# A change to a kernel

A Trainium2 kernel in Tile. Each change is traced through the code before it is run; then its result is given, and at the end why.

## The inputs

From the reference program:

~~~python
D_MODEL = 1024
BATCH = 1
SEQ = 256
DEPTH = 2
CHUNK = 64
N_MIXERS = 3
ALPHA = (2.0 * DEPTH) ** 0.25
BETA = (8.0 * DEPTH) ** -0.25
LN_EPS = 1e-5
RMS_EPS = 1e-6
SC_WIDTH = 3
MLA_HEADS = 8
QK_NOPE = 128
QK_ROPE = 64
V_HEAD = 128
Q_LORA = 3 * D_MODEL // 8
KV_LORA = D_MODEL // 4
ROPE_THETA = 10000.0
Q_BLOCK = 128
CONF_WIDTH = 31
D_FF = 4 * D_MODEL
N_A = len(range(0, DEPTH, N_MIXERS))
N_B = len(range(1, DEPTH, N_MIXERS))
N_C = len(range(2, DEPTH, N_MIXERS))
DEPTH_2 = 1
LEFT_CHUNKS = 8
BAND = LEFT_CHUNKS + 1
EPS = 1e-5
D_FF_2 = 2816
SSD_HEADS = 16
SSD_HEAD_DIM = 64
SSD_INNER = SSD_HEADS * SSD_HEAD_DIM
SSD_GROUPS = 2
SSD_STATE = 128
CONV_WIDTH = 4
CONV_DIM = SSD_INNER + 2 * SSD_GROUPS * SSD_STATE
ATT_HEADS = 8
ATT_HEAD_DIM = 64
ATT_INNER = ATT_HEADS * ATT_HEAD_DIM
MAX_REL = 256
MIX_WIDTH = SSD_INNER + ATT_INNER
PROJ_DIM = SSD_INNER + CONV_DIM + SSD_HEADS + 3 * ATT_INNER
_drawn_inputs = setup_inputs
def setup_inputs(seed=0):
    out = dict(first_inputs(seed))
    for name, value in second_inputs(seed + 1).items():
        if name != "x":
            out[name + "_2"] = value
    return out
def setup_inputs(seed=0):
    import zlib
    import numpy as np
    out = dict(_drawn_inputs(seed))
    spreads = {}
    factors = {'mla_g_q': 8.0,
     'mla_g_kv': 8.0,
     'ffn1_norm_2': 5.394,
     'mix_norm_2': 2.936,
     'conv_b_2': 15.315,
     'ssd_norm_2': 27.529,
     'rel_bias_2': 26.563,
     'ffn2_norm_2': 23.028,
     'final_norm_2': 22.773,
     'd_skip_2': 46.108}
    for name, (base, spread) in spreads.items():
        noise = np.random.default_rng([zlib.crc32(name.encode()), seed]).standard_normal(out[name].shape)
        drawn = base * np.exp(spread * noise) if base else spread * noise
        out[name] = __import__('jax').numpy.asarray(drawn.astype(out[name].dtype))
    for name, factor in factors.items():
        out[name] = (out[name] * factor).astype(out[name].dtype)
    return out
~~~

## The kernel

This version passes the check below. Parts that the changes do not touch are left out, as marked.

~~~python
from contextlib import ExitStack, nullcontext
import concourse.bass as bass
import concourse.tile as tile
from concourse import mybir
from concourse._compat import with_exitstack
from concourse.masks import make_identity
F32 = mybir.dt.float32
F32R = mybir.dt.float32r
BF16 = mybir.dt.bfloat16
AF = mybir.ActivationFunctionType
ALU = mybir.AluOpType
AX = mybir.AxisListType
ENG = mybir.EngineType
P = 128
D = 1024
S = 256
ALPHA = 4.0 ** 0.25
LN_EPS = 1e-5
MLA_EPS = 1e-6
RMS_EPS = 1e-5
D_FF = 4096
D_FF_2 = 2816
# ... lines 23 to 29 stand in the diff
W_BUFS = 11
WORK_BUFS = 36
BC_BUFS = 3
ALL = ("sc", "mlp0", "mla", "mlp1", "ffn1", "hyb", "ffn2")
def bank_heads(hh, b):
    return list(range(b, 8, 2)) if hh == 0 else [4 * (b // 2) + b % 2 + i for i in (0, 2)]
class Feat:
    def __init__(self, core, n):
        self.n = n
        m = (n + 1) // 2
        self.h = [core.work(F32R, "fh") for _ in range(m)]
        self.l = [core.work(F32R, "fl") for _ in range(m)]
    def full(self, k):
        s = slice((k % 2) * S, (k % 2) * S + S)
        return self.h[k // 2][:, s], self.l[k // 2][:, s]
    def half(self, k, hh):
        a = (k % 2) * S + hh * P
        return self.h[k // 2][:, a:a + P], self.l[k // 2][:, a:a + P]
    def pair(self, t, hh):
        s = slice(hh * P, hh * P + P)
        return (self.h[t].rearrange("p (c s) -> p c s", c=2)[:, :, s],
                self.l[t].rearrange("p (c s) -> p c s", c=2)[:, :, s])
class Wide:
    def __init__(self, core, n):
        self.n = n
        self.t = [core.work(F32R, "fx") for _ in range(n)]
# ... lines 56 to 59 left out
    def half(self, k, hh):
        a = hh * P
        return self.t[k][:, a:a + P], self.t[k][:, S + a:S + a + P]
class Core:
    def __init__(self, ctx, tc, t, out, phases):
# ... lines 65 to 68 left out
        self.const = pool("const", 1)
# ... lines 70 to 74 left out
        self.smallp = pool("small", 28)
        self.psp = pool("ps", 8, space=bass.MemoryType.PSUM)
        self.ident = self.const.tile([P, P], F32, tag="ident", name="ident")
        make_identity(nc, self.ident)
        self.nhalf = self.const.tile([P, 1], F32, tag="nhalf", name="nhalf")
        nc.vector.memset(self.nhalf, -0.5)
        self.x = [self.const.tile([P, D], F32, tag=f"x{i}", name=f"x{i}") for i in range(2)]
# ... lines 82 to 86 left out
        self.xT = None
        self.trq = []
        self.normq = []
    def work(self, dt=F32, name="wk"):
        return self.workp.tile([P, 512], dt, tag="work", name=name)
    def ps(self, name="ps"):
        return self.psp.tile([P, 512], F32, tag="ps", name=name)
    def small(self, n=16, name="sm", dt=F32):
        return self.smallp.tile([P, 32], dt, tag="small", name=name)[:, :n]
    def bc(self, src, n=D, name="bc"):
        t = self.bcp.tile([P, D], F32, tag="bc", name=name)
        self.nc.sync.dma_start(out=t[:, :n], in_=src.partition_broadcast(P))
# ... lines 99 to 107 left out
    def dma_ahead(self):
        while self.n_dma < len(self.plan) and self.n_dma < self.n_split + RAW_BUFS:
            src, nk, nn = self.plan[self.n_dma][:3]
            r = self.rawp.tile([P, SUB], F32, tag="raw", name="raw")
            if len(self.plan[self.n_dma]) > 3:
                self.nc.sync.dma_start(out=r.rearrange("p (b k n) -> p b k n", b=2, k=nk), in_=src)
            else:
                self.nc.sync.dma_start(out=r[:, :nk * nn].rearrange("p (k n) -> p k n", k=nk), in_=src)
            self.raw[self.n_dma] = r
            self.n_dma += 1
    def pump(self, n=99):
        nc = self.nc
        self.dma_ahead()
        while n > 0 and self.n_split < len(self.plan) and self.n_split < self.n_rel + W_BUFS:
            i = self.n_split
            _, nk, nn = self.plan[i][:3]
# ... lines 124 to 127 left out
            with self.tc.issue_after(self.gate[i]) if i in self.gate else nullcontext():
                nc.scalar.copy(h[:, :m], r[:, :m])
            nc.vector.tensor_tensor(out=l[:, :m], in0=r[:, :m], in1=h[:, :m].bitcast(F32), op=ALU.subtract)
# ... lines 131 to 149 left out
    def wcol(self, ps, xT, ws, c0):
        mm = self.nc.tensor.matmul
        parts = [(w[0][:, k, c0:c0 + P], w[1][:, k, c0:c0 + P]) for w in ws for k in range(w[0].shape[1])]
        for k, w in enumerate(parts):
            x = xT.full(k)
            mm(ps, lhsT=w[0], rhs=x[0], start=k == 0, stop=False)
            mm(ps, lhsT=w[0], rhs=x[1], start=False, stop=False)
        for k, w in enumerate(parts):
            mm(ps, lhsT=w[1], rhs=xT.full(k)[0], start=False, stop=k == len(parts) - 1)
    def wblock(self, ps, xT, ws, c0=0):
        for c in range(2):
            self.wcol(ps[:, c * S:(c + 1) * S], xT, ws, c0 + c * P)
    def wide(self, out, ws, c0):
        mm = self.nc.tensor.matmul
        xT, ps = self.xT, self.ps("wd")
        parts = [(w[0][:, k, c0:c0 + P], w[1][:, k, c0:c0 + P]) for w in ws for k in range(w[0].shape[1])]
        for k, w in enumerate(parts):
            mm(ps, lhsT=w[0], rhs=xT.both(k), start=k == 0, stop=False)
        for k, w in enumerate(parts):
            mm(ps[:, :S], lhsT=w[1], rhs=xT.full(k)[0], start=False, stop=k == len(parts) - 1)
        self.nc.scalar.copy(out, ps[:, S:])
        self.nc.vector.tensor_tensor(out=out, in0=ps[:, :S], in1=out, op=ALU.add)
# ... lines 172 to 176 left out
    def xblock(self, ps, xT, hh, ws):
        parts = [(w[0][:, k], w[1][:, k]) for w in ws for k in range(w[0].shape[1])]
        for k, w in enumerate(parts):
            self.mmx(ps, xT.half(k, hh), w, k == 0, k == len(parts) - 1)
    def xwide(self, ps, xT, hh, ws, k0):
        out = ps.rearrange("p (b n) -> p b n", b=2)
        for i in range(4):
            w = ws[i // 2]
            self.mmx(out, xT.half(k0 + i, hh), (w[0][:, i % 2], w[1][:, i % 2]), k0 + i == 0, k0 + i == 7)
# ... lines 186 to 189 left out
    def split_to(self, src, h, l):
        self.nc.scalar.copy(h, src)
        self.nc.vector.tensor_tensor(out=l, in0=src, in1=h.bitcast(F32), op=ALU.subtract)
    def split_pairs(self, ps, m, feat, t0, hh):
        to = []
        if isinstance(feat, Wide):
            for i in range(m):
                h, l = feat.half(2 * t0 + i, hh)
                to.append((ps[:, i * P:(i + 1) * P], h, l))
            m = 0
        for i in range(0, m, 2):
            j = min(2, m - i)
            h, l = feat.pair(t0 + i // 2, hh)
            to.append((ps[:, i * P:(i + j) * P].rearrange("p (c s) -> p c s", c=j), h[:, :j], l[:, :j]))
        for src, h, l in to:
            self.nc.scalar.copy(h, src)
        for src, h, l in to:
            self.nc.vector.tensor_tensor(out=l, in0=src, in1=h.bitcast(F32), op=ALU.subtract)
    def transpose_split(self, src, feat, k0, hh, n):
        for g in range(0, n, 4):
            m = min(4, n - g)
            ps = self.ps("tp")
            for i in range(m):
                self.nc.tensor.transpose(ps[:, i * P:(i + 1) * P], src[g + i], self.ident)
            self.split_pairs(ps, m, feat, (k0 + g) // 2, hh)
    def silu_ahead(self, src):
        self.nc.scalar.activation(self.small(1, "sa"), src[:, :1], AF.Silu)
    def later(self, f):
        self.trq.append(f)
# ... lines 219 to 226 left out
    def rstd(self, var, eps, var2=None, name="rstd"):
        r = self.small(1, name)
        if var2 is None:
            self.nc.vector.tensor_scalar(out=r, in0=var, scalar1=eps, scalar2=None, op0=ALU.add)
        else:
            self.nc.vector.scalar_tensor_tensor(out=r, in0=var, scalar=eps, in1=var2, op0=ALU.add, op1=ALU.add)
        self.nc.gpsimd.tensor_tensor(out=r, in0=r, in1=self.nhalf, op=ALU.pow)
        return r
    def layer_norm(self, hh, acc, g, b):
        nc, x = self.nc, self.x[hh]
        st = self.small(12, "bn")
        for n in range(2):
            s = slice(n * 512, n * 512 + 512)
            nc.vector.scalar_tensor_tensor(out=x[:, s], in0=x[:, s], scalar=ALPHA, in1=acc[n], op0=ALU.mult, op1=ALU.add)
            nc.vector.bn_stats(st[:, n * 6:n * 6 + 6], x[:, s])
        mv = self.small(2, "mv")
        nc.vector.bn_aggr(mv, st)
        r = self.rstd(mv[:, 1:2], LN_EPS)
        for n in range(2):
            s = slice(n * 512, n * 512 + 512)
            nc.vector.scalar_tensor_tensor(out=x[:, s], in0=x[:, s], scalar=mv[:, 0:1], in1=g[:, s], op0=ALU.subtract, op1=ALU.mult)
            last = nc.vector.scalar_tensor_tensor(out=x[:, s], in0=x[:, s], scalar=r, in1=b[:, s], op0=ALU.mult, op1=ALU.add)
        self.norm_end = last.ins
    def new_xT(self):
        self.xT = Wide(self, 8)
    def x_to_T(self, hh, src=None):
        src = src or [self.x[hh][:, k * P:(k + 1) * P] for k in range(8)]
        xT = self.xT
        self.transpose_split(src, xT, 0, hh, 8)
    def rms(self, hh, g, eps=RMS_EPS):
        nc, x = self.nc, self.x[hh]
        ss = self.small(2, "ss")
        hs = [self.work(name="rh") for _ in range(2)]
        for n in range(2):
            nc.scalar.activation(hs[n], x[:, n * 512:n * 512 + 512], AF.Square, scale=1.0 / 32.0, accum_out=ss[:, n:n + 1])
        r = self.rstd(ss[:, 0:1], eps, ss[:, 1:2])
        for n in range(2):
            s = slice(n * 512, n * 512 + 512)
            nc.vector.scalar_tensor_tensor(out=hs[n], in0=x[:, s], scalar=r, in1=g[:, s], op0=ALU.mult, op1=ALU.mult)
        self.last_h = hs
        return [hs[k // 4][:, (k % 4) * P:(k % 4 + 1) * P] for k in range(8)]
    def residual(self, hh, acc, c):
        nc, x = self.nc, self.x[hh]
        for n in range(2):
            s = slice(n * 512, n * 512 + 512)
            nc.vector.scalar_tensor_tensor(out=x[:, s], in0=acc[n], scalar=c, in1=x[:, s], op0=ALU.mult, op1=ALU.add)
    def prepare(self, hh):
        if self.next_gain is None:
            self.normq.append(lambda: self.x_to_T(hh))
        else:
            hs = self.rms(hh, self.g)
            self.normq.append(lambda: self.x_to_T(hh, hs))
    def out_chunk(self, acc, yT, k, hh, wt, first, last, ns=(0, 1)):
        for n in ns:
            s = slice(n * 512, n * 512 + 512)
            self.mmx(acc[n], yT.half(k, hh), (wt[0][:, 0, s], wt[1][:, 0, s]), first, last)
# ... lines 283 to 285 left out
        p = []
        for b in range(4):
            for o in (1, 2, 0):
                p += [self.packed(self.t["sc_w_in"][0, (o * D + b * S) // P + c], 8) for c in range(2)]
        return p + [self.w("sc_w_out", k, 1, 0, D) for k in range(8)]
    def start_sc(self):
        nc = self.nc
        src, nk, nn = self.plan[0]
        raw = self.rawp.tile([P, SUB], F32, tag="raw", name="raw")
        wh = self.whp.tile([P, SUB], F32R, tag="wh", name="wh")
# ... lines 296 to 312 stand in the diff
        self.new_xT()
        xT = self.xT
        def hi(n):
            nc.scalar.copy(h[:, half[n]], r[:, half[n]])
        def lo(n):
# ... lines 318 to 329 stand in the diff
        self.raw.pop(0)
        self.wt[0] = (h, l)
        self.n_split = 1
        self.dma_ahead()
    def sc(self, fin):
        nc, xT = self.nc, self.xT
        cw = self.const.tile([P, 3, 8], F32, tag="sccw", name="sccw")
        nc.sync.dma_start(out=cw, in_=self.t["sc_conv_w"])
        vT = Feat(self, 8)
        for b in range(4):
            for o in range(3):
# ... lines 341 to 346 left out
                elif o == 1:
                    u = self.work(name="u")
                    nc.vector.tensor_tensor(out=u, in0=c_sb, in1=g, op=ALU.mult)
                    v = self.work(name="v")
                    for c in range(2):
                        ct = 2 * b + c
                        uc, vc = u[:, c * S:(c + 1) * S], v[:, c * S:(c + 1) * S]
                        nc.scalar.activation(vc, uc, AF.Copy, scale=cw[:, 2, ct:ct + 1])
                        for j in (1, 2):
                            nc.vector.scalar_tensor_tensor(out=vc[:, j:], in0=uc[:, :S - j], scalar=cw[:, 2 - j, ct:ct + 1],
                                                           in1=vc[:, j:], op0=ALU.mult, op1=ALU.add)
                else:
                    y = self.work(name="y")
                    nc.vector.tensor_tensor(out=y, in0=v, in1=g, op=ALU.mult)
# ... lines 361 to 366 left out
    def constants(self):
        nc, const = self.nc, self.const
# ... lines 369 to 372 left out
        self.wdt = const.tile([P, 8, 32], F32R, tag="wdt", name="wdt")
        self.split_to(wdt, self.wdt[:, :, :16], self.wdt[:, :, 16:])
        self.par = const.tile([P, 3, 16], F32, tag="ssdp", name="ssdp")
        for i, n in enumerate(("dt_bias_2", "a_log_2", "d_skip_2")):
            nc.sync.dma_start(out=self.par[:, i, :], in_=self.t[n][0].partition_broadcast(P))
        self.cw = const.tile([P, 5, 12], F32, tag="cw2", name="cw2")
        nc.sync.dma_start(out=self.cw[:, :4, :], in_=self.t["conv_w_2"])
        nc.sync.dma_start(out=self.cw[:, 4, :], in_=self.t["conv_b_2"])
        self.fcol = const.tile([P, 2, 8], F32, tag="fcol", name="fcol")
        for i in range(2):
            nc.vector.tensor_copy(self.fcol[64 * i:64 * i + 64, 0, :], self.par[64 * i:64 * i + 64, 2, i::2])
        self.one = const.tile([P, 1], F32, tag="one", name="one")
        nc.vector.memset(self.one, 1.0)
        self.tri = const.tile([P, P], F32, tag="tri", name="tri")
# ... lines 387 to 394 stand in the diff
        gq, gkv = pt[:, :384], pt[:, 384:640]
        rt = pt[:, 640:].rearrange("p (h c r) -> p h c r", h=2, c=2)
        nc.sync.dma_start(out=gq, in_=self.t["mla_g_q"][0].partition_broadcast(P))
        nc.sync.dma_start(out=gkv, in_=self.t["mla_g_kv"][0].partition_broadcast(P))
        nc.sync.dma_start(out=rt, in_=self.t["c_rope"].rearrange("(h p) c r -> p h c r", p=P))
        self.mla_par = gq, gkv, rt
    def tail(self, acc, items, first, fin, flush_at):
        ws = self.take(len(items))
        self.load_norm()
        m = len(items) - 1
        for i, (f, k) in enumerate(items):
# ... lines 406 to 410 left out
        for i, (f, k) in enumerate(items):
# ... lines 412 to 417 left out
    def last_half(self, acc, items, ws, coef):
# ... lines 419 to 421 left out
        ss = self.small(4, "ss")
        sq, y = [[self.work(name=n) for _ in range(2)] for n in ("sq", "y")]
        parts = ((0, 512, 0, 512, acc[0], False), (512, S, 512, 512, acc[1], False), (768, S, 768, S, last, True))
        for j, (c, n, rc, rn, ps, start) in enumerate(parts):
            s = slice(c, c + n)
            for i, (f, k) in enumerate(items):
                self.mmx(ps[:, :n], f.half(k, 1), (ws[i][0][:, 0, s], ws[i][1][:, 0, s]), start and i == 0, i == m)
            r = slice(rc, rc + rn)
            nc.vector.scalar_tensor_tensor(out=x[:, r], in0=ps[:, :rn], scalar=coef, in1=x[:, r], op0=ALU.mult, op1=ALU.add)
            o = slice(c % 512, c % 512 + n)
            nc.scalar.activation(sq[c // 512][:, o], x[:, s], AF.Square, scale=1.0 / 32.0, accum_out=ss[:, j:j + 1])
            nc.vector.tensor_tensor(out=y[c // 512][:, o], in0=x[:, s], in1=g[:, s], op=ALU.mult)
            if j == 1:
                nc.vector.tensor_tensor(out=ss[:, 3:4], in0=ss[:, 0:1], in1=ss[:, 1:2], op=ALU.add)
        r = self.rstd(ss[:, 2:3], RMS_EPS, ss[:, 3:4])
        nc.vector.tensor_scalar(out=y[1], in0=y[1], scalar1=r, scalar2=None, op0=ALU.mult)
        nc.scalar.activation(y[0], y[0], AF.Copy, scale=r)
# ... lines 439 to 442 left out
    def mlp_order(self, nb, head, tail):
        o = []
        if head < nb:
            o.append(("a", head))
        na = head + 1
        for j in range(nb - tail):
            o.append(("b", j))
            if j >= head - 1 and na < nb:
                o.append(("a", na))
                na += 1
        while na < nb:
            o.append(("a", na))
# ... lines 455 to 463 left out
    def relu2(self, ps, n=512):
        nc = self.nc
        r = self.work(name="r")
        nc.scalar.activation(r[:, :n], ps[:, :n], AF.Relu)
# ... lines 468 to 470 left out
    def head_T(self, src, hT, j0, hh):
        def tr():
            tp = self.ps("tp")
            for i in range(4):
                self.nc.tensor.transpose(tp[:, i * P:(i + 1) * P], src[:, i * P:(i + 1) * P], self.ident)
            to = [(tp[:, i * S:(i + 1) * S].rearrange("p (c s) -> p c s", c=2), *hT[j0 + i].pair(0, hh)) for i in range(2)]
            for part, h, l in to:
                self.nc.scalar.copy(h, part)
            for part, h, l in to:
                self.nc.vector.tensor_tensor(out=l, in0=part, in1=h.bitcast(F32), op=ALU.subtract)
# ... lines 481 to 483 left out
        for hh in range(2):
# ... lines 485 to 487 left out
    def mlp(self, fin):
        nc, xT = self.nc, self.xT
# ... lines 490 to 492 left out
        for hh in range(2):
            for j in range(self.HEAD):
                if hh == 0:
                    ws.append(self.take(2, 0))
                if j % 2 == 0:
                    ps = self.ps("m1")
                self.xwide(ps, xT, hh, ws[j], 4 * (j % 2))
# ... lines 500 to 508 left out
        for c, j in self.mlp_order(nb, self.HEAD, self.TAIL):
            if c == "a":
# ... lines 511 to 515 left out
                nc.vector.scalar_tensor_tensor(out=r2, in0=s, scalar=0.0, in1=s, op0=ALU.max, op1=ALU.mult)
# ... lines 517 to 532 left out
    def ffn(self, fin):
        nc, xT = self.nc, self.xT
        nb = D_FF_2 // S
        hT = {j: Feat(self, 2) for j in range(self.HEAD2)}
        def gated(pg, pu):
# ... lines 538 to 540 left out
            nc.vector.tensor_tensor(out=p, in0=sg, in1=pu, op=ALU.mult)
            return p
        ws = []
        for hh in range(2):
            pg, pu = self.ps("pg"), self.ps("pu")
            for i in range(4):
                if hh == 0:
                    ws.append(self.take(2, 0))
                self.xwide((pg, pu)[i // 2], xT, hh, ws[i], 4 * (i % 2))
# ... lines 550 to 557 left out
        for c, j in self.mlp_order(nb, self.HEAD2, self.TAIL2):
            if c == "a":
                pss = []
                for o in range(2):
                    ws = self.take(2)
                    pss.append(self.wide_block(ws, "gu"))
# ... lines 564 to 578 left out
    def rope(self, src, dst, hh, nh):
# ... lines 580 to 582 left out
        bcst = lambda a, n: a.unsqueeze(1).to_broadcast([P, nh, n])
        nc.vector.tensor_tensor(out=m[:, :, :32], in0=src[:, :, 32:], in1=bcst(sinv[:, :32], 32), op=ALU.mult)
        nc.vector.tensor_tensor(out=m[:, :, 32:], in0=src[:, :, :32], in1=bcst(sinv[:, 32:], 32), op=ALU.mult)
        nc.vector.tensor_tensor(out=dst, in0=src, in1=bcst(cosv, 64), op=ALU.mult)
        nc.vector.tensor_tensor(out=dst, in0=dst, in1=m, op=ALU.add)
    def mla(self, fin):
        nc, xT = self.nc, self.xT
# ... lines 590 to 593 left out
        kp = [self.work(name="kp")[:, :P] for _ in range(2)]
# ... lines 595 to 598 left out
        def norm_part(ps, n, g, sc):
            h = self.work(name="ch")
            ss = self.small(1, "ss")
            nc.scalar.activation(h[:, :n], ps[:, :n], AF.Square, scale=sc, accum_out=ss)
            r = self.rstd(ss, MLA_EPS)
            nc.vector.scalar_tensor_tensor(out=h[:, :n], in0=ps[:, :n], scalar=r, in1=g, op0=ALU.mult, op1=ALU.mult)
            return h
        def chain_kv(hh, ps):
            h = norm_part(ps, 256, gkv, 1.0 / 16.0)
            self.rope(ps[:, 256:320].unsqueeze(1), kp[hh][:, 0:64].unsqueeze(1), hh, 1)
# ... lines 609 to 612 left out
        def kp_T():
            tp = self.ps("tp")
            for hh in range(2):
                nc.tensor.transpose(tp[:, hh * P:(hh + 1) * P], kp[hh], self.ident)
            nc.scalar.copy(kpeT[:, :S], tp[:, :S])
            for e in range(2):
                r = slice(64 * e, 64 * e + 64)
                nc.scalar.copy(kz[r, e * P:(e + 1) * P], tp[r, :P])
# ... lines 621 to 623 left out
        for hh in range(2):
# ... lines 625 to 627 left out
            self.xblock(pkv[:, :320], xT, hh, wdkv)
# ... lines 629 to 632 left out
            self.xblock(pq[:, :384], xT, hh, wdq)
# ... lines 634 to 642 left out
        qpeT = [self.work(name="qpeT") for _ in range(2)]
        def q_pe(hh):
            ps = self.ps("qpe")
            for g in range(2):
                o = ps[:, g * S:(g + 1) * S].rearrange("p (h r) -> p h r", r=64)
                for k in range(3):
                    v = lambda w: w[:, 0, :].rearrange("p (h r) -> p h r", r=192)[:, :, 128:192]
                    w = wuq[3 * g + k]
                    self.mmx(o, cqT.half(k, hh), (v(w[0]), v(w[1])), k == 0, k == 2)
            qpe = self.work(name="qpe")
            self.rope(ps.rearrange("p (h r) -> p h r", r=64), qpe.rearrange("p (h r) -> p h r", r=64), hh, 8)
            def tr():
                tp = self.ps("tp")
                for i in range(4):
                    nc.tensor.transpose(tp[:, i * P:(i + 1) * P], qpe[:, i * P:(i + 1) * P], self.ident)
                for i in range(2):
                    nc.scalar.copy(qpeT[i].rearrange("p (c s) -> p c s", c=2)[:, :, hh * P:(hh + 1) * P],
                                   tp[:, i * S:(i + 1) * S].rearrange("p (c s) -> p c s", c=2))
            self.later(tr)
        def v_proj(hh, n):
            ps = self.ps("v")
            s = slice(n * 512, n * 512 + 512)
            for k in range(2):
                self.mmx(ps, ckvT.half(k, hh), (wuv[k][0][:, 0, s], wuv[k][1][:, 0, s]), k == 0, k == 1)
            vt[hh][n] = self.work(name="vt")
            nc.scalar.copy(vt[hh][n], ps)
        kT, qT, pt = {}, {}, {}
        def k_proj(g):
            for i in (2 * g, 2 * g + 1):
                ps = self.ps("kT")
# ... lines 673 to 675 left out
        def q_proj(g):
            for i in (2 * g, 2 * g + 1):
                ps = self.ps("qT")
                for c in range(2):
                    self.wcol(ps[:, c * S:(c + 1) * S], cqT, wuq[3 * g:3 * g + 3], ((2 * i + c) % 4) * 192)
                qT[i] = self.work(name="qT")
                nc.vector.tensor_copy(qT[i], ps)
        oT = Feat(self, 8)
        def mask(ps, nk):
            nc.vector.memset(ps.rearrange("p (h k) -> p h k", k=nk)[:64, :, nk - 64:], NEG)
        def scores0(heads):
            ps = self.ps("sc")
            for i, h in enumerate(heads):
                o = ps[:, i * P:(i + 1) * P]
                c = (h % 2) * S
                nc.tensor.matmul(o, lhsT=qT[h // 2][:, c:c + P], rhs=kT[h // 2][:, c:c + P], start=True, stop=False)
# ... lines 692 to 695 left out
        def scores1(heads):
            banks = [self.ps("sc") for _ in range(2)]
            o = lambda i: banks[i % 2][:, (i // 2) * S:(i // 2 + 1) * S]
            def nope(i, start):
                h = heads[i]
                c = (h % 2) * S
                nc.tensor.matmul(o(i), lhsT=qT[h // 2][:, c + P:c + S], rhs=kT[h // 2][:, c:c + S], start=start, stop=not start)
            def rope(i, start):
                h = heads[i]
                c = ((h // 2) % 2) * S
                r = slice((h % 2) * 64, (h % 2) * 64 + 64)
# ... lines 707 to 710 left out
            for ps in banks:
                mask(ps, S)
            return [(ps, 1, heads[e::2]) for e, ps in enumerate(banks)]
        def soft(ps, hh, heads):
# ... lines 715 to 717 left out
            nc.vector.tensor_tensor(out=pv, in0=pv, in1=rc.unsqueeze(2).to_broadcast([P, len(heads), nk]), op=ALU.mult)
            for i, h in enumerate(heads):
# ... lines 720 to 724 left out
        def pv(hh, g, pT):
            out = self.ps("oT")
            for h in range(4):
                o, vs = out[:, h * P:(h + 1) * P], slice(h * P, (h + 1) * P)
# ... lines 729 to 751 left out
        sc = [scores0(heads(0))] + scores1(heads(0))
        for a in sc:
# ... lines 754 to 759 left out
        b0 = pv_T(1, 0)
        self.pump(2)
        sc = [scores0(heads(1))]
        pv(0, 0, a0)
        sc += scores1(heads(1))
        soft(*sc[0])
        pv(1, 0, b0)
        soft(*sc[1])
        self.pump(2)
        soft(*sc[2])
# ... lines 770 to 794 left out
    def softmax(self, src, nh, nk, scale):
        nc = self.nc
        v = src.rearrange("p (h k) -> p h k", k=nk)
        mx = self.small(nh, "mx")
        nc.vector.reduce_max(out=mx, in_=v, axis=AX.X)
        nb = self.small(nh, "nb")
        nc.vector.tensor_scalar(out=nb, in0=mx, scalar1=-scale, scalar2=None, op0=ALU.mult)
        p = self.work(name="pp")
        sm = self.small(nh, "sums")
        for i in range(nh):
            s = slice(i * nk, (i + 1) * nk)
            e = nc.scalar.activation(p[:, s], src[:, s], AF.Exp, bias=nb[:, i:i + 1], scale=scale, accum_out=sm[:, i:i + 1])
        self.exp_end = e.ins
        rc = self.small(nh, "rc")
        nc.vector.reciprocal(rc, sm)
        return p, rc
    def pT(self, parts):
        tp = self.ps("tp")
        n = len(parts)
        for i, a in enumerate(parts):
            self.nc.tensor.transpose(tp[:, i * P:(i + 1) * P], a, self.ident)
        t = self.work(name="pT")
        self.nc.scalar.copy(t[:, :n * P], tp[:, :n * P])
# ... lines 818 to 827 left out
    def hyb(self, fin):
        nc, xT = self.nc, self.xT
        tri, par, cw = self.tri, self.par, self.cw
        xin = self.small(32, "xin")
# ... lines 832 to 834 left out
        for hh in range(2):
            for o in range(2):
                ps = self.ps("vz")
                for i in range(2):
                    if hh == 0:
                        ws.append(self.take(2, 0))
                    self.xwide(ps, xT, hh, ws[2 * o + i], 4 * i)
# ... lines 842 to 847 left out
                if o == 0:
                    nc.scalar.copy(t, ps)
# ... lines 850 to 853 left out
                if hh == 1 and o == 0:
                    ps = self.ps("dt")
                    for k in range(8):
                        for i in range(2):
                            nc.tensor.matmul(ps[:32, :S], lhsT=self.wdt[:, k, :], rhs=xT.full(k)[i], start=k == 0 and i == 0, stop=k == 7 and i == 1)
                    dtT = self.work(name="dtT")
                    nc.scalar.copy(dtT[:32, :S], ps[:32, :S])
        ps = self.ps("dt")
        for hh in range(2):
            nc.tensor.transpose(ps[:, hh * 32:hh * 32 + 32], dtT[:32, hh * P:hh * P + P], self.ident[:32, :32])
        for hh in range(2):
            o = xin[:, hh * 16:hh * 16 + 16]
            nc.vector.tensor_tensor(out=o, in0=ps[:, hh * 32:hh * 32 + 16], in1=par[:, 0, :], op=ALU.add)
            nc.vector.tensor_tensor(out=o, in0=ps[:, hh * 32 + 16:hh * 32 + 32], in1=o, op=ALU.add)
# ... lines 868 to 870 left out
        def conv(b):
# ... lines 872 to 875 left out
            for c in range(2):
                ct = 2 * b + c
                uc, vc = u[:, c * S:(c + 1) * S], v[:, c * S:(c + 1) * S]
                nc.scalar.activation(vc, uc, AF.Identity, scale=cw[:, 3, ct:ct + 1], bias=cw[:, 4, ct:ct + 1])
                for j in (1, 2, 3):
                    nc.vector.scalar_tensor_tensor(out=vc[:, j:], in0=uc[:, :S - j], scalar=cw[:, 3 - j, ct:ct + 1],
                                                   in1=vc[:, j:], op0=ALU.mult, op1=ALU.add)
# ... lines 883 to 889 left out
        def gate_T():
            ps = self.ps("gcol")
            nc.tensor.transpose(ps[:, :8], grow, self.ident[:8, :8])
            nc.scalar.copy(self.fcol[:, 1, :], ps[:, :8])
            for i in range(2):
                szT[i] = self.work(name="z")
            for hh in range(2):
                tp = self.ps("tp")
                for i in range(4):
                    nc.tensor.transpose(tp[:, i * P:(i + 1) * P], sz0[hh][:, i * P:(i + 1) * P], self.ident)
                for i in range(2):
                    nc.scalar.copy(szT[i].rearrange("p (c s) -> p c s", c=2)[:, :, hh * P:(hh + 1) * P],
                                   tp[:, i * S:(i + 1) * S].rearrange("p (c s) -> p c s", c=2))
# ... lines 903 to 911 left out
        dt, dA, ea = self.small(32, "dt"), self.small(32, "dA"), self.small(16, "ea")
        dth, dtl = self.small(32, "dth", F32R), self.small(32, "dtl", F32R)
        e, s1, s2, q = (self.small(32, n) for n in ("e", "s1", "s2", "q"))
        nc.vector.scalar_tensor_tensor(out=e, in0=xin, scalar=-1.0, in1=xin, op0=ALU.mult, op1=ALU.max)
        nc.scalar.activation(e, e, AF.Exp, scale=-1.0)
        nc.scalar.activation(ea, par[:, 1, :], AF.Exp)
        nc.vector.tensor_scalar(out=q, in0=e, scalar1=2.0, scalar2=None, op0=ALU.add)
        nc.vector.reciprocal(q, q)
        nc.vector.tensor_tensor(out=s1, in0=e, in1=q, op=ALU.mult)
        nc.vector.tensor_tensor(out=s2, in0=s1, in1=s1, op=ALU.mult)
        nc.vector.tensor_scalar(out=q, in0=s2, scalar1=2.0 / 17.0, scalar2=2.0 / 15.0, op0=ALU.mult, op1=ALU.add)
        for c in (13.0, 11.0, 9.0, 7.0, 5.0, 3.0, 1.0):
            nc.vector.tensor_tensor(out=q, in0=q, in1=s2, op=ALU.mult)
            nc.vector.tensor_scalar(out=q, in0=q, scalar1=2.0 / c, scalar2=None, op0=ALU.add)
        nc.vector.tensor_tensor(out=q, in0=q, in1=s1, op=ALU.mult)
        nc.vector.scalar_tensor_tensor(out=dt, in0=xin, scalar=0.0, in1=q, op0=ALU.max, op1=ALU.add)
        for hh in range(2):
            s = slice(hh * 16, hh * 16 + 16)
            nc.vector.scalar_tensor_tensor(out=dA[:, s], in0=dt[:, s], scalar=-1.0, in1=ea, op0=ALU.mult, op1=ALU.mult)
        nc.vector.tensor_copy(dth, dA)
        nc.vector.tensor_tensor(out=dtl, in0=dA, in1=dth.bitcast(F32), op=ALU.subtract)
        cb = []
        def cbm():
            bT, cT = xbc.pop(4), xbc.pop(5)
            for g in range(2):
                ps = self.ps("cb")
                c = g * S
                nc.tensor.matmul(ps[:, :S], lhsT=bT[:, c:c + P], rhs=cT[:, c:c + S], start=True, stop=True)
                nc.tensor.matmul(ps[:, S:S + P], lhsT=bT[:, c + P:c + S], rhs=cT[:, c + P:c + S], start=True, stop=True)
                t = self.work(name="cb")
                nc.vector.tensor_tensor(out=t[:, :P], in0=ps[:, :P], in1=tri, op=ALU.mult)
                nc.vector.tensor_copy(t[:, P:S], ps[:, P:S])
                nc.vector.tensor_tensor(out=t[:, S:S + P], in0=ps[:, S:S + P], in1=tri, op=ALU.mult)
                cb.append(t)
        xs = [[None, None], [None, None]]
        def xs_T(n):
            for hh in range(2):
                tp = self.ps("tp")
                for i in range(4):
                    ct = 4 * n + i
# ... lines 952 to 1005 stand in the diff
        def y_mm(q4, wt):
            n = q4 // 2
            ps = self.ps("y")
            for c in range(2):
                i0 = 2 * c
                o = lambda e: ps[64 * e:64 * e + 64, c * S:(c + 1) * S]
                s = lambda e: slice((4 * q4 + i0 + e) % 8 * 64, (4 * q4 + i0 + e) % 8 * 64 + 64)
                for e in range(2):
                    nc.tensor.matmul(o(e), lhsT=xs[0][n][:, s(e)], rhs=wt[c][:, e * S:(e + 1) * S], start=True, stop=False)
                for e in range(2):
                    nc.tensor.matmul(o(e)[:, P:], lhsT=xs[1][n][:, s(e)], rhs=wt[2][:, (i0 + e) * P:(i0 + e + 1) * P], start=False, stop=True)
            return ps
        def y_gate(q4, ps):
            v, z = xbc[q4], szT[q4]
            for c in range(2):
                s = slice(c * S, (c + 1) * S)
                nc.vector.scalar_tensor_tensor(out=v[:, s], in0=v[:, s], scalar=self.fcol[:, 0, 2 * q4 + c:2 * q4 + c + 1], in1=ps[:, s],
                                               op0=ALU.mult, op1=ALU.add)
            nc.vector.tensor_tensor(out=v, in0=v, in1=z, op=ALU.mult)
            nc.scalar.activation(z, v, AF.Square, scale=1.0 / 32.0)
            if q4 == 0:
                nc.gpsimd.tensor_tensor(out=sqs, in0=z[:, :S], in1=z[:, S:], op=ALU.add)
            else:
                for c in range(2):
                    nc.gpsimd.tensor_tensor(out=sqs, in0=sqs, in1=z[:, c * S:(c + 1) * S], op=ALU.add)
            for c in range(2):
                s = slice(c * S, (c + 1) * S)
                nc.scalar.activation(yT.h[q4][:, s], v[:, s], AF.Copy, scale=self.fcol[:, 1, 2 * q4 + c:2 * q4 + c + 1])
            for c in range(2):
                s = slice(c * S, (c + 1) * S)
                nc.vector.scalar_tensor_tensor(out=yT.l[q4][:, s], in0=v[:, s], scalar=self.fcol[:, 1, 2 * q4 + c:2 * q4 + c + 1],
                                               in1=yT.h[q4][:, s].bitcast(F32), op0=ALU.mult, op1=ALU.subtract)
        ry = [None, None]
        def y_scale():
            ps = self.ps("ss")
            for hh in range(2):
                nc.tensor.matmul(ps[:, hh:hh + 1], lhsT=sqs[:, hh * P:(hh + 1) * P], rhs=self.one, start=True, stop=True)
            for hh in range(2):
                ry[hh] = self.rstd(ps[:, hh:hh + 1], RMS_EPS)
        pp = {}
        bias = {}
        def load_bias(hh, b):
            nk = P * (hh + 1)
            bt = self.work(name="bias")
# ... lines 1050 to 1067 stand in the diff
            p, rc = self.softmax(bias[hh, b], nh, nk, 1.0)
            pv = p.rearrange("p (h k) -> p h k", k=nk)
            nc.vector.tensor_tensor(out=pv, in0=pv, in1=rc.unsqueeze(2).to_broadcast([P, nh, nk]), op=ALU.mult)
            for i, h in enumerate(bank_heads(hh, b)):
                pp[hh, h] = p[:, i * nk:(i + 1) * nk]
        def att_T(hh, b):
            nh = 4 // (hh + 1)
            return self.pT([pp[hh, b * nh + i][:, c * P:(c + 1) * P] for i in range(nh) for c in range(hh + 1)])
        def att_mm(hh, b, pT, out):
            nh = 4 // (hh + 1)
            for i0 in range(0, nh, 2):
                pair = (b * nh + i0) // 2
                for c in range(hh + 1):
                    for e in range(2):
                        h = b * nh + i0 + e
                        a = ((i0 + e) * (hh + 1) + c) * P
                        nc.tensor.matmul(out[64 * e:64 * e + 64, pair * P:(pair + 1) * P], lhsT=vt[c][:, h * 64:h * 64 + 64], rhs=pT[:, a:a + P],
# ... lines 1085 to 1096 stand in the diff
        y0 = y_mm(0, w0)
# ... lines 1098 to 1113 stand in the diff
        for b in (2, 3):
            load_bias(1, b)
        y0 = y_mm(2, w0)
# ... lines 1117 to 1124 stand in the diff
        ch(0, 0)
        ch(1, 0)
        self.rel()
        y1 = y_mm(3, w1)
        for b in range(2):
            soft(0, b)
        y_gate(3, y1)
# ... lines 1132 to 1139 stand in the diff
        ch(0, 2)
        ch(1, 2)
        self.rel()
        for b in (2, 3):
            soft(1, b)
        ch(0, 3)
        ch(1, 3)
        self.rel()
        self.silu_ahead(pp[1, 7])
        ws += self.take(8, 0)
        pa = [att_T(0, 0)]
        ch(0, 4)
        pa.append(att_T(0, 1))
# ... lines 1153 to 1190 left out
    def run(self):
        nc, t = self.nc, self.t
        plans = {"sc": self.plan_sc, "mlp0": lambda: self.plan_mlp(0), "mla": self.plan_mla, "mlp1": lambda: self.plan_mlp(1),
                 "ffn1": lambda: self.plan_ffn(1), "hyb": self.plan_hyb, "ffn2": lambda: self.plan_ffn(2)}
        run = {"sc": self.sc, "mlp0": self.mlp, "mla": self.mla, "mlp1": self.mlp, "ffn1": self.ffn, "hyb": self.hyb, "ffn2": self.ffn}
        gain = {"ffn1": t["ffn1_norm_2"][0], "hyb": t["mix_norm_2"][0], "ffn2": t["ffn2_norm_2"][0], None: t["final_norm_2"]}
        ln = {"sc": ("ln_mix", 0), "mlp0": ("ln_ff", 0), "mla": ("ln_mix", 1), "mlp1": ("ln_ff", 1)}
# ... lines 1198 to 1204 left out
        if ph[0] == "sc":
# ... lines 1206 to 1215 left out
        if ph[0] != "sc":
            self.constants()
        for i, p in enumerate(ph):
# ... lines 1219 to 1225 left out
            def finish(hh, acc, p):
# ... lines 1227 to 1235 left out
                src = [self.x[hh][:, n * 512:n * 512 + 512] for n in range(2)]
                if self.next_gain is not None:
                    self.rms(hh, self.g)
                    src = self.last_h
                for n in range(2):
                    nc.sync.dma_start(out=self.out[0, hh * P:(hh + 1) * P, n * 512:n * 512 + 512], in_=src[n])
# ... lines 1242 to 1252 left out
def lay_out(inputs):
# ... lines 1254 to 1275 left out
    a["c_tri"] = np.triu(np.ones((P, P), np.float32))
# ... lines 1277 to 1290 left out
~~~

## The check

Each version is built for the chip and then run in the instruction-level simulator with its race detector on. The run must end, and the outputs must be finite and agree with the reference within bounds. A version can fail by a data race, a semaphore race, a deadlock, NaN or inf, wrong values, a read of memory that it has not written, or a refusal by the build. The simulator fills memory that was never written with NaN and refuses most reads of bytes that still belong to an earlier tile. Tile gives a tile its slot at its first write; tiles of one tag take their slots in the order in which the code first writes them, while other ready work may be reordered; a deadlock over slots is found when the kernel is built. The race detector takes semaphore waits and drains, with what follows from them, as order. Queue order serves between TensorE's matmuls and transposes, except in the row-tile case below; on another engine it does not order a compute instruction's write after an earlier compute instruction's read, whatever the distance. It also counts as data races, when nothing orders them, two engines on one PSUM bank and 32-partition quadrant, reads included; two matmuls from different row tiles of one tiling mode into one bank and quadrant; and two Pool instructions in which different Q7 cores both read or both write the same 16 partitions, the cores being counted from each operand's start partition. A wait on an engine's compute instruction covers its earlier compute instructions. Most reads of SBUF or PSUM bytes last written under another tensor's name are refused, padding included.

## Change 1, to the kernel above

~~~diff
--- before.py
+++ after.py
@@ -23,7 +23,7 @@
 NEG = -1e30
 MLA_SCALE = 192.0 ** -0.5
 PRIO = 10
-WARM = 10
+WARM = 6
 HOLD = 5
 SUB = 1024
 RAW_BUFS = 4
@@ -296,17 +296,9 @@
         wl = self.wlp.tile([P, SUB], F32R, tag="wl", name="wl")
         r, h, l = (a.rearrange("p (k n) -> p k n", k=nk) for a in (raw, wh, wl))
         half = (slice(0, nk // 2), slice(nk // 2, nk))
-        def load_x(hh, n):
-            s = slice(n * 512, n * 512 + 512)
-            nc.sync.dma_start(out=self.x[hh][:, s], in_=self.t["x"][0, hh * P:(hh + 1) * P, s])
-        def load_w(n):
-            nc.sync.dma_start(out=r[:, half[n]], in_=src[:, half[n]])
-        load_x(0, 0)
-        load_x(0, 1)
-        load_x(1, 0)
-        load_w(0)
-        load_x(1, 1)
-        load_w(1)
+        for hh in range(2):
+            nc.sync.dma_start(out=self.x[hh], in_=self.t["x"][0, hh * P:(hh + 1) * P, :])
+        nc.sync.dma_start(out=r, in_=src)
         self.raw[0] = raw
         self.n_dma = 1
         self.dma_ahead()
@@ -318,12 +310,19 @@
             nc.vector.tensor_tensor(out=l[:, half[n]], in0=r[:, half[n]], in1=h[:, half[n]].bitcast(F32), op=ALU.subtract)
         with self.tc.manual_schedule(engines={ENG.Activation, ENG.DVE, ENG.PE}):
             ps = self.ps("warm")
-            for i in range(WARM):
-                nc.tensor.transpose(ps[:, :P], self.ident, self.ident)
-            for hh, n in ((0, 0), (0, 1), (1, 0)):
+            def warm(n):
+                for i in range(n):
+                    nc.tensor.matmul(ps[:, :P], lhsT=self.ident, rhs=self.ident, start=True, stop=True)
+            def x_part(hh, n):
                 self.transpose_split([self.x[hh][:, k * P:(k + 1) * P] for k in range(4 * n, 4 * n + 4)], xT, 4 * n, hh, 4)
+            warm(WARM)
+            x_part(0, 0)
+            x_part(0, 1)
+            warm(2)
+            x_part(1, 0)
             hi(0)
-            self.transpose_split([self.x[1][:, k * P:(k + 1) * P] for k in range(4, 8)], xT, 4, 1, 4)
+            x_part(1, 1)
+            warm(4)
             hi(1)
             lo(0)
             lo(1)
@@ -387,8 +386,12 @@
         nc.sync.dma_start(out=self.tri, in_=self.t["c_tri"])
         self.ur = const.tile([P, P], F32R, tag="ur", name="ur")
         nc.vector.tensor_scalar(out=self.ur, in0=self.tri, scalar1=-1.0, scalar2=1.0, op0=ALU.mult, op1=ALU.add)
-        self.ones = const.tile([P, P], F32R, tag="onesr", name="onesr")
-        nc.vector.tensor_scalar(out=self.ones, in0=self.tri, scalar1=0.0, scalar2=1.0, op0=ALU.mult, op1=ALU.add)
+        self.mc = const.tile([P, P], F32R, tag="mc", name="mc")
+        m = self.tri[:, 63:64]
+        nc.vector.tensor_scalar(out=self.mc, in0=self.tri, scalar1=m, scalar2=None, op0=ALU.subtract)
+        self.pick = const.tile([P, 32], F32R, tag="pick", name="pick")
+        nc.vector.tensor_copy(self.pick[:, 16:], m.to_broadcast([P, 16]))
+        nc.vector.tensor_tensor(out=self.pick[:, :16], in0=self.ident[:, :16], in1=self.ident[:, 32:48], op=ALU.add)
     def mla_constants(self):
         nc = self.nc
         pt = self.const.tile([P, 896], F32, tag="mlap", name="mlap")
@@ -952,54 +955,57 @@
                     a = (ct % 2) * S + hh * P
                     nc.tensor.transpose(tp[:, i * P:(i + 1) * P], xbc[ct // 2][:, a:a + P], self.ident)
                 xs[hh][n] = self.work(name="xs")
-                nc.scalar.copy(xs[hh][n], tp)
+                d = dt[:, hh * 16 + 8 * n:hh * 16 + 8 * n + 8].unsqueeze(2).to_broadcast([P, 8, 64])
+                v = lambda a: a.rearrange("p (h f) -> p h f", f=64)
+                nc.vector.tensor_tensor(out=v(xs[hh][n]), in0=v(tp), in1=d, op=ALU.mult)
         qT, kT = [], []
         def qk(to):
             to.append(self.wide_block(self.take(2), "qk"))
             self.rel(2)
-        R = {}
-        def make_R(q4):
+        eb = [None, None]
+        cT = self.work(F32R, "cT")[:, :S]
+        def sums():
+            dq = self.work(F32R, "dq")
+            v = dq[:, :S].rearrange("p (h j d n) -> p h j d n", h=2, j=2, d=2)
+            nc.vector.tensor_scalar(out=dq[:, :S].rearrange("p (a b) -> p a b", a=2), in0=tri.unsqueeze(1).to_broadcast([P, 2, P]),
+                                    scalar1=0.0, scalar2=None, op0=ALU.mult)
+            nc.vector.tensor_scalar(out=cT[64:, :].rearrange("p (a b) -> p a b", a=2), in0=tri[64:, :].unsqueeze(1).to_broadcast([64, 2, P]),
+                                    scalar1=0.0, scalar2=None, op0=ALU.mult)
+            for j, part in enumerate((dth, dtl)):
+                for d in range(2):
+                    nc.vector.tensor_copy(v[:, :, j, d, :16], part.bitcast(F32).rearrange("p (h n) -> p h n", h=2))
+            ps = self.ps("cs")
             for hh in range(2):
-                for j, part in enumerate((dth, dtl)):
-                    r = self.work(F32R, "R")
-                    for i in range(4):
-                        h = hh * 16 + 4 * q4 + i
-                        a = part[:, h:h + 1].bitcast(F32)
-                        if j == 0:
-                            nc.scalar.activation(r[:, i * P:(i + 1) * P], tri, AF.Copy, scale=a)
-                        else:
-                            nc.gpsimd.tensor_scalar(out=r[:, i * P:(i + 1) * P], in0=tri, scalar1=a, scalar2=None, op0=ALU.mult)
-                    R[q4, hh, j] = r
+                for j in range(2):
+                    nc.tensor.matmul(ps[:64, hh * P:(hh + 1) * P], lhsT=v[:, hh, j].rearrange("p d n -> p (d n)"), rhs=self.mc, start=j == 0, stop=j == 1)
+            nc.scalar.copy(cT[:64, :], ps[:64, :S])
+            nc.vector.tensor_tensor(out=cT[32:64, :], in0=ps[32:64, :S], in1=cT[32:64, :].bitcast(F32), op=ALU.subtract)
+            ps = self.ps("eb")
+            for j, part in enumerate((dth, dtl)):
+                nc.tensor.matmul(ps[:, :32], lhsT=self.mc, rhs=part, start=j == 0, stop=j == 1)
+            for j, part in enumerate((dth, dtl)):
+                nc.tensor.matmul(ps[:, 32:48], lhsT=self.ur, rhs=part[:, :16], start=j == 0, stop=False)
+                nc.tensor.matmul(ps[:, 32:48], lhsT=self.pick[:, 16:17].to_broadcast([P, P]), rhs=part[:, 16:], start=False, stop=j == 1)
+            eb[0], eb[1] = self.small(32, "eb"), self.small(16, "eb")
+            nc.vector.tensor_scalar(out=eb[0], in0=ps[:, :32], scalar1=-1.0, scalar2=None, op0=ALU.mult)
+            nc.vector.tensor_copy(eb[1], ps[:, 32:48])
         def seg(q4):
-            out = []
             c = cb[q4 // 2]
+            out = [self.work(name="dec") for _ in range(3)]
             for pr in range(2):
                 ps = self.ps("seg")
-                v = ps.rearrange("p (h l) -> p h l", l=S)
-                rr = lambda hh, j: R[q4, hh, j][:, pr * S:(pr + 1) * S].rearrange("p (h l) -> p h l", l=P)
                 h0 = 4 * q4 + 2 * pr
-                for j in range(2):
-                    nc.tensor.matmul(v[:, :, :P], lhsT=self.ur, rhs=rr(0, j), start=j == 0, stop=j == 1)
-                for j, part in enumerate((dth, dtl)):
-                    nc.tensor.matmul(v[:, :, P:], lhsT=self.ur, rhs=part[:, h0:h0 + 2].unsqueeze(2).to_broadcast([P, 2, P]), start=j == 0, stop=False)
-                for j in range(2):
-                    nc.tensor.matmul(v[:, :, P:], lhsT=self.ones, rhs=rr(1, j), start=False, stop=j == 1)
-                t = self.work(name="dec")
-                nc.scalar.activation(t, ps, AF.Exp)
                 for i in range(2):
-                    s = slice(i * S, (i + 1) * S)
-                    nc.vector.scalar_tensor_tensor(out=t[:, s], in0=t[:, s], scalar=dt[:, h0 + i:h0 + i + 1], in1=c[:, :S], op0=ALU.mult, op1=ALU.mult)
-                out.append(t)
-            ps = self.ps("seg")
-            for j in range(2):
-                nc.tensor.matmul(ps, lhsT=self.ur, rhs=R[q4, 1, j], start=j == 0, stop=j == 1)
-            t = self.work(name="dec")
-            nc.scalar.activation(t, ps, AF.Exp)
-            for i in range(4):
-                s = slice(i * P, (i + 1) * P)
-                h = 16 + 4 * q4 + i
-                nc.vector.scalar_tensor_tensor(out=t[:, s], in0=t[:, s], scalar=dt[:, h:h + 1], in1=c[:, S:S + P], op0=ALU.mult, op1=ALU.mult)
-            out.append(t)
+                    nc.tensor.matmul(ps[:, i * S:(i + 1) * S], lhsT=self.pick[:, h0 + i:h0 + i + 1].to_broadcast([P, P]), rhs=cT, start=True, stop=True)
+                for i in range(2):
+                    h, a = h0 + i, i * S
+                    for t, o, n, b in ((out[pr], a, 0, eb[0][:, h:h + 1]), (out[pr], a + P, P, eb[1][:, h:h + 1]),
+                                       (out[2], (2 * pr + i) * P, P, eb[0][:, 16 + h:17 + h])):
+                        nc.scalar.activation(t[:, o:o + P], ps[:, a + n:a + n + P], AF.Exp, bias=b)
+                v = out[pr].rearrange("p (h l) -> p h l", h=2)
+                nc.vector.scalar_tensor_tensor(out=v, in0=v, scalar=1.0, in1=c[:, :S].unsqueeze(1).to_broadcast([P, 2, S]), op0=ALU.min, op1=ALU.mult)
+            v = out[2].rearrange("p (h l) -> p h l", l=P)
+            nc.vector.scalar_tensor_tensor(out=v, in0=v, scalar=1.0, in1=c[:, S:S + P].unsqueeze(1).to_broadcast([P, 4, P]), op0=ALU.min, op1=ALU.mult)
             return out
         yT = Feat(self, 12)
         sqs = self.const.tile([P, S], F32, tag="sqs", name="sqs")
@@ -1050,18 +1056,23 @@
             bv = bt.rearrange("p (h k) -> p h k", k=nk)
             hs = bank_heads(hh, b)
             nc.sync.dma_start(out=bv, in_=self.t["c_rel"][hh * P:hh * P + P, hs[0]:hs[-1] + 1:2, :nk])
-            nc.gpsimd.memset(bv[:64, :, nk - 64:], NEG)
             bias[hh, b] = bt
-        def scores(hh, b):
+        def scores(hh, b0):
             nk = P * (hh + 1)
-            ps = self.ps("sc")
-            for i, h in enumerate(bank_heads(hh, b)):
-                pb = (h % 2) * 64
-                c = ((h // 2) % 2) * S
-                nc.tensor.matmul(ps[:, i * nk:(i + 1) * nk], lhsT=qT[h // 4][pb:pb + 64, c + hh * P:c + hh * P + P],
-                                 rhs=kT[h // 4][pb:pb + 64, c:c + nk], start=True, stop=True)
-            s = bias[hh, b]
-            nc.vector.scalar_tensor_tensor(out=s, in0=ps, scalar=0.125, in1=s, op0=ALU.mult, op1=ALU.add)
+            banks = [(self.ps("sc"), bank_heads(hh, b)) for b in (b0, b0 + 1)]
+            for i in range(512 // nk):
+                for ps, hs in banks:
+                    h = hs[i]
+                    pb = (h % 2) * 64
+                    c = ((h // 2) % 2) * S
+                    nc.tensor.matmul(ps[:, i * nk:(i + 1) * nk], lhsT=qT[h // 4][pb:pb + 64, c + hh * P:c + hh * P + P],
+                                     rhs=kT[h // 4][pb:pb + 64, c:c + nk], start=True, stop=True)
+            for b in (b0, b0 + 1):
+                bv = bias[hh, b].rearrange("p (h k) -> p h k", k=nk)
+                nc.gpsimd.memset(bv[:64, :, nk - 64:], NEG)
+            for b, (ps, hs) in zip((b0, b0 + 1), banks):
+                s = bias[hh, b]
+                nc.vector.scalar_tensor_tensor(out=s, in0=ps, scalar=0.125, in1=s, op0=ALU.mult, op1=ALU.add)
         def soft(hh, b):
             nk = P * (hh + 1)
             nh = 512 // nk
@@ -1085,12 +1096,11 @@
                                          start=c == 0, stop=c == hh)
         def att_end(hh, out):
             self.split_pairs(out, 4, yT, 4, hh)
-        make_R(0)
+        sums()
         qk(qT)
         cbm()
         xs_T(0)
         w0 = seg(0)
-        make_R(1)
         qk(kT)
         for b in range(2):
             load_bias(1, b)
@@ -1098,16 +1108,13 @@
         y_gate(0, y0)
         xs_T(1)
         w1 = seg(1)
-        make_R(2)
-        for b in range(2):
-            scores(1, b)
+        scores(1, 0)
         qk(qT)
         for b in range(2):
             soft(1, b)
         y1 = y_mm(1, w1)
         y_gate(1, y1)
         w0 = seg(2)
-        make_R(3)
         qk(kT)
         for b in range(2):
             load_bias(0, b)
@@ -1117,8 +1124,7 @@
         y_gate(2, y0)
         w1 = seg(3)
         pa1 = [att_T(1, b) for b in range(2)]
-        for b in range(2):
-            scores(0, b)
+        scores(0, 0)
         ws = self.take(4, 0)
         accy = self.new_acc()
         ch = lambda hh, k: self.out_chunk(accy[hh], yT, k, hh, ws[k], k == 0, k == 7)
@@ -1132,8 +1138,7 @@
         ch(0, 1)
         ch(1, 1)
         self.rel()
-        for b in (2, 3):
-            scores(1, b)
+        scores(1, 2)
         out1 = self.ps("ao")
         for b in range(2):
             att_mm(1, b, pa1[b], out1)
~~~

### Trace

1. Hunks in order.
   - `WARM` goes from 10 to 6.
   - `start_sc`: six split loads become two whole `x` loads and one weight load. Warm-up becomes fp32 matmuls in three bursts (6, 2, 4) into one `ps` tile "warm".
   - `constants`: `onesr` goes. `mc` [128,128] and `pick` [128,32], both F32R, come.
   - `xs_T`: the ScalarE copy becomes a VectorE multiply by `dt`.
   - `make_R` and the R tiles go. `sums` makes `dq`, `cT` (tag work), PSUM "cs" and "eb", and two small tiles `eb`.
   - `seg` is rewritten with the same three "dec" tiles.
   - `load_bias` loses its memset. `scores(hh, b0)` handles two banks and does the memsets.
   - The call sites are edited to match.

2. Start section. `x[hh]` is [128,1024], matching the full row of `t["x"]`. `r` is [p,k,n], and the old code took `src[:, half[n]]` for the same view, so the whole `src` fits. `hi` and `lo` still find `half`. The warm tile holds one bank over all bursts, and each `x_part` takes one "tp" bank. At most 5 of 8 banks are needed even if no "tp" bank is reused. `ps[:, :P]` is written only by TensorE and never read. `x_part(hh,n)` gives `k0=4n`, so `t0=2n` and `feat.half(4n+i)`: (0,0), (0,1), (1,0), (1,1) cover all eight k for both halves.

3. Constants. `tri[k,l]=1` for k<=l. `m=tri[:,63:64]` is 1 for k<=63, so `mc[k,l]=tri[k,l]-m[k]` holds only -1, 0 and 1, exact in F32R. `pick[:, :16]` is ident columns 0..15 plus 32..47, so column h is 1 at partitions h and 32+h. `pick[:,16:]` is m. All 32 columns are written. Space: minus 512 B, plus 512 B and 128 B, a small growth.

4. `sums`, `dq`. The view of 256 columns is h=2, j=2, d=2, n=32. A zero fill (tri times 0, tri finite) comes first, then heads 0..15 go into n<16. `v[:, hh, j]` flattens to 64 contiguous columns: 0..15 heads, 16..31 zero, 32..47 heads, 48..63 zero. The matmul gives `ps[:64]` = cum(l)-cum(63) for that half. Group hh=0 has ended when hh=1 issues `start`. The bank-wide bit clear therefore costs nothing, since bits are cleared but not data (the Trainium skill, PSUM page).

5. `sums`, `cT`. Is any row unwritten when K=128 reads it? Rows 64..127 are zeroed by `cT[64:, :]`. Rows 0..63 are copied by ScalarE, and rows 32..63 are then replaced by ps minus high part. The two VectorE inputs and the output start at partition 32. Rows 16..31 and 48..63 are zero. Both engines read bank "cs", but the subtract also reads what the copy wrote, so it waits. Every row has a value.

6. `eb`. The first 32 columns are cum(m)-cum(63) per half and head, negated into `eb[0]`. Columns 32..47: `ur[k,m]` is 1 for k>m, summing the first half's tail, plus `pick[:,16:17]` broadcast, adding the second half's cum(63). Groups follow one another. The lhsT step is 0 over 128 columns with both operands F32R. The Trainium skill gives no ban on a zero step, and its fast-load range includes 0, but the builder's own rule is not printed. This stays a residual risk.

7. `seg` algebra. Product of pick column h with `cT` = high + low for head h on every output row.
   - First quadrant: exp(c0(l)-c0(m)), the old sum over m<k<=l.
   - Cross quadrant: c1(l) + tail + cum1(63) = cum1(l) + tail, the old value.
   - Third tile: c1(l)-c1(m), with bias `eb[0][:,16+h]`.
   For q4=0, pr=0, h=0,1: `out[0]` columns 0..511 are filled in four pieces, and `out[2]` gets 0..255. pr=1 fills `out[1]` and `out[2]` 256..511. At q4=3, pr=1, h0=14: pick columns 14 and 15, bias up to column 31. All are in bounds.

8. Does the unmasked triangle break anything? For l<m the exponent is positive and may overflow. The old form gave zero there. `op0=ALU.min` with 1.0 comes before the multiply by `c`, whose `:P` and `S:S+P` parts were multiplied by `tri`. Inf becomes 1, and 1 times 0 is 0. No inf-minus-inf occurs, since `cT` and `eb` are finite sums. An inf could rest in a "dec" tile between the activation and the clamp; the output stays finite. Valid entries have exponent <=0 up to rounding, and centring at 63 bounds the cancellation.

9. `dt` moved. Old weights carried `dt[m,h]` on the partition; now `xs[hh][n]` carries it: columns `hh*16+8n..+8`, each spread over 64 features. `y_mm` reads `xs[0]` with `wt[0]`/`wt[1]` and `xs[1]` with `wt[2]`, matching old columns h and 16+h. The skip term uses `xbc`, unscaled. The multiply has one PSUM input and one SBUF input. It closes.

10. Names and slots. `cbm` assigns its own local `cT`, so the outer one is not hidden from `sums` or `seg`. `cT` is created by `work` but takes a slot at its first write in `sums`. Long-lived work tiles: one `cT`, against up to eight R tiles before. Small pool: two more of 28 held to `seg(3)`, while `dth` and `dtl` end earlier. "dec" first writes run out[0], out[2], out[1], each having readers after `seg` only in the following `y_mm`. No cycle shows.

11. `scores`. Heads for (1,0): [0,2] and [1,3]; (1,2): [4,6] and [5,7]; (0,0): evens and odds. Could two row tiles meet in one bank? Each bank has one parity, hence one `pb`; the interleaved matmuls go to different banks. Loop counts 512//256=2 and 512//128=4 match. At `scores(1,2)` the four accumulators plus two "sc" are 6 banks, then "ao" makes 7.

12. Memset. The bias tile is filled by the DMA of `load_bias`, then by Pool on partitions 0..63, then read by the add; Tile tracks all three under one tile. Every `soft` follows its `scores`. Pool touches no PSUM, and its start partition 0 keeps cores 0..3 on their own partitions. The other Pool work in `y_gate` also starts at 0.

13. Left-out lines might still use `self.ones`; no printed line does.

14. Weighing. No certain fault was found. The riskiest new access is the K=128 read of `cT`, closed by the `cT[64:, :]` zero fill. The riskiest arithmetic is the possible overflow, closed by `min` before the mask. What remains is a builder objection to the broadcast stationary operand or a check on intermediate inf. The forecast is a pass.

Verdict before the run: it passes the check (chance of passing: 77 in 100).

### Result

The version produced NaN or inf.

~~~text
NonfiniteError: dt.float32@seg_7793_set:[[512, 128], [1, 128]]_acted has 6722 nonfinite elements, 41.02783203125%
~~~

## Trying a fix

Steps 8 and 14 found it: the Exp in `seg` on a [128, 128] piece of a 512-wide "seg" tile gives 6722 nonfinite values of 16384 (41.03%), fitting the overflow at l<m; the check refuses them before `ALU.min` runs.

~~~diff
--- before.py
+++ after.py
@@ -1002,7 +1002,9 @@
                     for t, o, n, b in ((out[pr], a, 0, eb[0][:, h:h + 1]), (out[pr], a + P, P, eb[1][:, h:h + 1]),
                                        (out[2], (2 * pr + i) * P, P, eb[0][:, 16 + h:17 + h])):
-                        nc.scalar.activation(t[:, o:o + P], ps[:, a + n:a + n + P], AF.Exp, bias=b)
+                        nc.vector.tensor_scalar(out=t[:, o:o + P], in0=ps[:, a + n:a + n + P], scalar1=b, scalar2=0.0, op0=ALU.add, op1=ALU.min)
+                nc.scalar.activation(out[pr], out[pr], AF.Exp)
                 v = out[pr].rearrange("p (h l) -> p h l", h=2)
                 nc.vector.scalar_tensor_tensor(out=v, in0=v, scalar=1.0, in1=c[:, :S].unsqueeze(1).to_broadcast([P, 2, S]), op0=ALU.min, op1=ALU.mult)
+            nc.scalar.activation(out[2], out[2], AF.Exp)
             v = out[2].rearrange("p (h l) -> p h l", l=P)
             nc.vector.scalar_tensor_tensor(out=v, in0=v, scalar=1.0, in1=c[:, S:S + P].unsqueeze(1).to_broadcast([P, 4, P]), op0=ALU.min, op1=ALU.mult)
~~~

VectorE adds the bias and clamps the exponent at 0, so Exp receives no positive value in any of the three tiles; valid exponents are unchanged up to rounding. No tile is added and the first writes of "dec" keep their order. The new form mixes a pointer `scalar1` with an immediate `scalar2`. Rounding of large centred sums, or a race that the early stop hid, could still fail the check; a pass is the likelier outcome. Chance of passing: 83 in 100.

The patched version passed the check.

The run confirms that clamping the exponent before `AF.Exp` removes the nonfinite values, and that a pointer `scalar1` beside an immediate `scalar2` builds; the patched version was not run on a chip. The patch cures the overflow. It gives up the bias fused into Exp, and adds a VectorE pass over the "seg" banks. The cross quadrant's clamp and the kept `ALU.min` with 1.0 were not tested alone.

## Why change 1 failed

An intermediate inf in an `AF.Exp` result fails this check even where a later instruction removes it; the message itself shows this. Before the change, contracting the `tri`-scaled R tiles with `ur` gave 0 for l<m, so Exp never saw a positive argument. By the code, `ALU.min` would turn an inf into 1 and the zero of `tri` in `c` would then make it 0; likely only the checker objects (no chip was run).

The trace in hindsight. Step 8 went wrong. It found the exact event, "An inf could rest in a "dec" tile between the activation and the clamp", then closed it with "the output stays finite". The check lists "NaN or inf" among the failures without limiting that entry to the outputs. Step 8 also left the size of the exponent unestimated. With up to 127 terms of `-dA`, an average near 0.7 already passes 88.7, where fp32 exp overflows, and the scaled inputs (`mix_norm_2` among them) gave no ground for assuming less.

Step 14 again called the overflow "closed by `min` before the mask", carried the intermediate inf as a leftover risk and still ranked a pass first. Step 10's "up to eight R tiles" is loose: each `make_R` makes four, and in the code each `seg` stands before the next `make_R`. The algebra in steps 4 to 7 holds: the patched version keeps the centred sums and passes.

To carry over. When a mask is moved from before an `AF.Exp` to after it, bound the argument on the entries to be masked; under a check that rejects inf on the way, a later `min` does not help.
